# A change to a kernel

A Trainium2 kernel in raw Bass. Each change is traced through the code before it is run; then its result is given, and at the end why.

## The inputs

From the reference program:

~~~python
D_MODEL = 1024
BATCH = 1
SEQ = 512
DEPTH = 2
GRID_W = 64
CTX_LEN = 256
EPS = 1e-6
N_MIXERS = 3
POOL_SLOT, ATTN_SLOT, SGU_SLOT = 0, 1, 2
N_POOL_LAYERS = len(range(POOL_SLOT, DEPTH, N_MIXERS))
N_ATTN_LAYERS = len(range(ATTN_SLOT, DEPTH, N_MIXERS))
N_SGU_LAYERS = len(range(SGU_SLOT, DEPTH, N_MIXERS))
CTX_LAST_READER = max([i for i in range(DEPTH) if i % N_MIXERS == ATTN_SLOT], default=-1)
POOL_WINDOWS = (2, 4, 8, 16)
POOL_GROUPS = len(POOL_WINDOWS)
POOL_CH = D_MODEL // POOL_GROUPS
HEAD_DIM = 64
N_Q_HEADS = D_MODEL // HEAD_DIM
N_KV_HEADS = 4
Q_PER_KV = N_Q_HEADS // N_KV_HEADS
Q_DIM = N_Q_HEADS * HEAD_DIM
KV_DIM = N_KV_HEADS * HEAD_DIM
QKV_DIM = Q_DIM + 2 * KV_DIM
ROPE_THETA = 10000.0
ROPE_AXIS_DIM = HEAD_DIM // 2
Q_BLOCK = 128
CHUNK = 128
SGU_WIDTH = D_MODEL
SGU_CH = 128
SGU_GROUPS = SGU_WIDTH // SGU_CH
N_EXPERT_GROUPS = 4
EXPERTS_PER_GROUP = 4
N_EXPERTS = N_EXPERT_GROUPS * EXPERTS_PER_GROUP
TOPK_IN_GROUP = 2
D_EXPERT = 256
def setup_inputs(seed=0):
    out = dict(first_inputs(seed))
    for name, value in second_inputs(seed + 1).items():
        if name != "x":
            out[name + "_2"] = value
    return out
def setup_inputs(seed=0):
    import zlib
    import numpy as np
    out = dict(_drawn_inputs(seed))
    spreads = {}
    factors = {'norm1_g': 4.539,
     'pool_ls': 3.415,
     'attn_qg': 8.0,
     'attn_kg': 8.0,
     'moe_brg': 20.754,
     'moe_bre': 37.401,
     'norm2_g': 6.733,
     'pool_b': 3.188,
     'ffn_conv_b_2': 20.933,
     'norm_gains_2': 4.614}
    for name, (base, spread) in spreads.items():
        noise = np.random.default_rng([zlib.crc32(name.encode()), seed]).standard_normal(out[name].shape)
        drawn = base * np.exp(spread * noise) if base else spread * noise
        out[name] = __import__('jax').numpy.asarray(drawn.astype(out[name].dtype))
    for name, factor in factors.items():
        out[name] = (out[name] * factor).astype(out[name].dtype)
    return out
~~~

## The kernel

This version passes the check below. Parts that the changes do not touch are left out, as marked.

~~~python
import numpy as np
# ... lines 2 to 7 stand in the diff
ALU = mybir.AluOpType
ACT = mybir.ActivationFunctionType
AX = mybir.AxisListType
NB0, NB1 = 27, 23
EPS = 1e-6
NEG = -1e30
CELL = 2048
CELLS = 9
VEC = {}
CST = {}
def _lay(table, names):
    at = 0
    for name, n in names:
        table[name] = (at, n)
        at += n
    return at
NVEC = _lay(VEC, [("cc", 16), ("bmod", 96), ("n1g", 16), ("n2g", 16), ("poolb", 8), ("poolls", 8),
                  ("qg", 1), ("kg", 1), ("ng", 64), ("convw", 264), ("convb", 88), ("wr", 320), ("br", 2)])
# ... lines 26 to 29 left out
def build(nc, A):
    def phase(n):
        PHASES.append((n,int(nc.get_next_instruction_name().split('-')[1])))
    class Mark:
        def __init__(self, sem, key, val):
            self.sem, self.key, self.val = sem, key, val
    class Engine:
        def __init__(self, eng, name):
            self.eng, self.name, self.sem, self.n, self.seen = eng, name, nc.alloc_semaphore("s_" + name), 0, {}
        def w(self, *marks):
            for m in marks:
                if m is not None and self.seen.get(m.key, 0) < m.val:
                    self.eng.wait_ge(m.sem, m.val)
                    self.seen[m.key] = m.val
            return self
        def d(self, ins):
            ins.then_inc(self.sem, 1)
            self.n += 1
            return Mark(self.sem, self.name, self.n)
        def last(self):
            return Mark(self.sem, self.name, self.n)
    class Dma:
        def __init__(self, name):
            self.sem, self.name, self.n = nc.alloc_semaphore("d_" + name), "d_" + name, 0
        def d(self, ins):
            ins.then_inc(self.sem, 16)
            self.n += 16
            return Mark(self.sem, self.name, self.n)
# ... lines 58 to 60 left out
    pe, dve, act, pool = (Engine(nc.tensor, "pe"), Engine(nc.vector, "dve"), Engine(nc.scalar, "act"),
                          Engine(nc.gpsimd, "pool"))
    sp = Engine(nc.sync, "sp")
    T, V, S, G, Y = nc.tensor, nc.vector, nc.scalar, nc.gpsimd, nc.sync
    def join(*extra):
# ... lines 66 to 86 stand in the diff
    def VC(name, i=0, n=None):
        a, m = VEC[name]
        return vec[:, a + i:a + i + (m - i if n is None else n)]
    def W(off, *shape):
        n = 1
        for s in shape:
            n *= s
        assert off + n <= NW, (off, shape)
        v = work[:, off:off + n]
        names = "abcd"[:len(shape)]
        if len(shape) > 1:
            v = v.rearrange("p (%s) -> p %s" % (" ".join(names), " ".join(names)),
                            **{c: s for c, s in zip(names[1:], shape[1:])})
        return v
    def view(base, off, *shape):
        n = 1
        for s in shape:
            n *= s
        v = base[:, off:off + n]
        names = "abcd"[:len(shape)]
        if len(shape) > 1:
            v = v.rearrange("p (%s) -> p %s" % (" ".join(names), " ".join(names)),
# ... lines 109 to 114 stand in the diff
    class Unit:
        def __init__(self, src, n, reg=None):
            k = -(-n // CELL)
# ... lines 118 to 126 stand in the diff
                cell_free[i] = None
            self.ap = ring[:, self.c * CELL:self.c * CELL + n]
            self.m = cell_sem[self.c].next()
            sp_list.append((waits, self.ap, src, cell_sem[self.c].sem, reg))
        def v(self, *shape):
            return view(ring, self.c * CELL, *shape)
# ... lines 133 to 139 stand in the diff
    m_v = d_v.d(S.dma_start(vec[:, :], A["vec"]))
    m_c = d_c.d(S.dma_start(cst[:, :], A["cst"]))
    m_sc = dve.d(V.memset(sc[:, :, :], 0.0))
    m_sc = act.w(m_v, m_sc).d(S.activation(sc[:, :, 0:2], VC("cc").rearrange("p (k s) -> p k s", s=2), ACT.Silu))
    for e in (pe, dve, act, pool):
        e.w(m_c, m_v)
    xm, hm = [[[] for _ in range(8)] for _ in range(2)], [[] for _ in range(8)]
    def load_x():
        for X, src, q, s in ((XL, "xT", d_x, 0), (XC, "ctxT", d_xc, 1)):
            m = q.next()
            sp_list.append(([], X[:, :, :], A[src].rearrange("(c p) n -> p c n", p=128), q.sem, None))
            for c in range(8):
                xm[s][c] = [m]
    ident = C("ident")
    identb = sb("identb", 128, BF16)
    negm = sb("negm", 512, BF16)
# ... lines 156 to 160 left out
    def adaln_step(layer, n, b):
# ... lines 162 to 174 left out
        cols = PS[:, b, 128:256].rearrange("p (j s) -> p j s", s=32)[:, :, 0:2]
        bias = VC("bmod", layer * 48 + 4 * n, 4).unsqueeze(2).to_broadcast([128, 4, 2])
        bank[b] = [dve.w(m).d(V.tensor_tensor(mod[:, layer, 4 * n:4 * n + 4, :], cols, bias, ALU.add))]
# ... lines 178 to 191 left out
    sq_use, rs_use, sq_n = [None] * 4, [None, None], [0]
    def rstd(src, n, s, ready):
        phase('rstd')
        G = n // 128
# ... lines 196 to 209 left out
        bank[s] = [m]
# ... lines 211 to 219 left out
    def modulated(layer, k, out, streams, rs_=None):
        if rs_ is None:
            rs_ = {s: stats(s) for s in streams}
        marks = {}
        dve.w(pe.last(), act.last(), dve.last())
        for s in streams:
# ... lines 226 to 228 left out
            for c in range(8):
                o = out(c, s)
                m1 = dve.w(m).d(V.scalar_tensor_tensor(
# ... lines 232 to 238 left out
    HL = HB[:, 0:4096].rearrange("p (c n) -> p c n", n=512)
    def pool_mixer(rs_, filler):
        phase('pool_mixer')
        PH = HB[:, :].rearrange("p (c n) -> p c n", n=800)
        pads = [PH[:, :, 0:8], PH[:, :, 520:536], PH[:, :, 792:800]]
        for a in pads:
            mz = dve.d(V.memset(a, 0.0))
# ... lines 246 to 251 left out
        for g in range(4):
            h = 1 << g
            src = PH[:, 2 * g:2 * g + 2, :]
# ... lines 255 to 258 left out
            for st in range(g + 1):
                d = 1 << st
                dst = (Sa, Sb)[st % 2]
                m = dve.w(m).d(V.tensor_tensor(dst[:, :, 0:n - d], src[:, :, 0:n - d], src[:, :, d:n], ALU.add))
                n -= d
                src = dst
            dve.w(m)
            for s, (a, o, L) in enumerate(((8, 0, 512), (536, 512, 256))):
# ... lines 267 to 270 left out
                for at, t, k in ((0, 0, h), (8, L - h + 1, h - 1)):
# ... lines 272 to 274 left out
                    m1 = dve.d(V.tensor_tensor(tmp, src[:, :, a - h + t:a - h + t + k],
# ... lines 276 to 279 left out
            for mo in range(2):
                c = 2 * g + mo
                for s, (o, L, X) in enumerate(((0, 512, XL), (512, 256, XC))):
                    b = 2 + (2 * c + s) % 4
                    pe.w(*bank[b])
                    for k in range(2):
                        i = mm(PS[:, b, 0:L], w[:, g, k, mo * 128:(mo + 1) * 128], PT[:, 2 * g + k, o:o + L],
                               k == 0, k == 1)
                    mp = pe.d(i)
                    y = W(9600 + (s * 2 + c % 2) * 512, L)
                    ma = act.w(mp, prev).d(S.activation(y, PS[:, b, 0:L], ACT.Identity,
                                                        scale=plv[:, 0, c, s:s + 1], bias=plv[:, 1, c, s:s + 1]))
# ... lines 292 to 296 left out
        u.free(pe.last())
    XS, YS = A["xs"], A["ys"]
    d_xs0 = Dma("xs0")
    d_sc = [Dma(f"sc{i}") for i in range(12)]
# ... lines 301 to 309 stand in the diff
        m = dve.w(*after).d(V.memset(z, 0.0))
        act.w(m)
        zero_mark.append(d_xs0.d(S.dma_start(XS.rearrange("(b p) n -> p b n", p=128),
                                             z.unsqueeze(1).to_broadcast([128, NB0, 1024]))))
    def moe(layer, nt, NB, filler):
        phase('moe')
        streams = (0, 1) if nt == 6 else (0,)
        H = HT if nt == 6 else HL
        mh = modulated(layer, 1, lambda c, s: H[:, c, 0:512] if s == 0 else H[:, c, 512:768], streams)
        htok = W(0, 6, 1024)
        mt = []
        lt = W(6144, 768)
        segs = ((0, 512, 4), (512, 256, 5))[:len(streams)]
        wr = VC("wr", layer * 160, 160).rearrange("p (k e) -> p k e", e=20)
# ... lines 324 to 347 left out
        at = [6912]
# ... lines 349 to 357 left out
        L = new(nt, 20)
        chain = [dve.w(m_l).d(V.tensor_copy(L, PS[:, 6, 0:nt * 20].rearrange("p (t e) -> p t e", e=20)))]
        bank[6] = [chain[0]]
# ... lines 361 to 383 left out
        step(V.scalar_tensor_tensor(out=e2, in0=O1, scalar=-3e38, in1=ein, op0=ALU.mult, op1=ALU.add))
# ... lines 385 to 420 left out
        bank[4] = bank[5] = [chain[0]]
# ... lines 422 to 454 left out
        def load(b):
            q = d_xs[b % 3]
            m = q.next()
            sp_list.append(([*sc_marks, xs_use.get(b - 3)], xs[b % 3], XS[b * 128:(b + 1) * 128, :], q.sem, None))
# ... lines 459 to 489 left out
        def down(b):
# ... lines 491 to 499 left out
            ms = []
            for hf in range(2):
# ... lines 502 to 506 left out
                dst = yb[b % 2][:, hf * 512:(hf + 1) * 512]
                if hf:
                    mk = dve.w(m, y_use.get(b - 2)).d(V.tensor_copy(dst, PS[:, k, :]))
                else:
                    mk = act.w(m, y_use.get(b - 2)).d(S.activation(dst, PS[:, k, :], ACT.Copy))
# ... lines 512 to 536 left out
        use = [None, None]
        tm = []
        for t in range(nt):
            gm = []
            pool.w(use[t % 2])
            for i in range(2):
                n = 2 * (t % 2) + i
                gm.append(d_ga[n].d(G.indirect_dma_start(
                    gb[n], None, YS[:, :], bass.IndirectOffsetOnAxis(slot[:, i, t:t + 1].bitcast(U32), 0))))
            n = 2 * (t % 2)
            m = dve.w(gm[0]).d(V.tensor_scalar(ytok[:, t, :], gb[n], gate[:, 0, t:t + 1], None, ALU.mult))
            use[t % 2] = dve.w(gm[1], m).d(V.scalar_tensor_tensor(
                out=ytok[:, t, :], in0=gb[n + 1], scalar=gate[:, 1, t:t + 1], in1=ytok[:, t, :],
                op0=ALU.mult, op1=ALU.add))
            tm.append(use[t % 2])
        for c in range(8):
            for s in streams:
                X, ts_ = ((XL, range(4)), (XC, range(4, 6)))[s]
                b = (c % 2) * 2 + s
                pe.w(*bank[b], *[tm[t] for t in ts_])
                for i, t in enumerate(ts_):
                    q = T.transpose(PS[:, b, i * 128:(i + 1) * 128], ytok[:, t, c * 128:(c + 1) * 128], ident)
                m = pe.d(q)
                n = len(ts_) * 128
                bank[b] = [dve.w(m).d(V.scalar_tensor_tensor(
                    out=X[:, c, :], in0=PS[:, b, 0:n], scalar=mod[:, layer, 40 + c, s:s + 1], in1=X[:, c, :],
# ... lines 563 to 569 stand in the diff
        st = W(o + 1536 + 3072, 2, 2, 3)
        p_use, t_use, pm, tmk = [None, None], {}, {}, {}
        rot = [0]
        def chain(u, h):
            p, t = units_[u]
            m = scores(p, t, h)
            s3 = PS[:, 2 * h:2 * h + 2, :].rearrange("p a n -> p (a n)")[:, 0:768]
            x = st[:, u % 2, h, :]
            P = Pb[h]
            if bias is not None:
                b1, b2 = bias(p, t, h)
# ... lines 581 to 585 left out
            m2 = act.w(m1, p_use[h]).d(S.activation(P, s3, ACT.Exp, bias=x[:, 0:1], accum_out=x[:, 1:2]))
# ... lines 587 to 590 left out
        def turn(u, h):
            mk = []
            for i in range(2):
# ... lines 594 to 600 left out
                dst = Tb[u % 2][h][:, 3 * i:3 * i + 3, :].rearrange("p a n -> p (a n)")
                if i == 0:
                    k = act.w(m, t_use.get(u - 2)).d(S.activation(dst, PS[:, b, 0:384], ACT.Copy))
                else:
                    k = dve.w(m, t_use.get(u - 2)).d(V.tensor_copy(dst, PS[:, b, 0:384]))
                bank[b] = [k]
                mk.append(k)
            p_use[h] = m
            tmk[(u, h)] = mk
        def pv(u):
            p, t = units_[u]
            if t == 0:
                pe.w(*bank[6])
            pe.w(*tmk[(u, 0)], *tmk[(u, 1)])
            for n in range(6):
                for h in range(2):
                    i = mm(PS[64 * h:64 * h + 64, 6, t * 128:(t + 1) * 128], values(p, t, n, h), Tb[u % 2][h][:, n, :],
# ... lines 618 to 630 stand in the diff
                chain(u + 1, 1)
            pv(u)
    d_rope = Dma("rope")
    def attention():
        phase('attention')
        mh = modulated(1, 0, lambda c, s: HT[:, c, 0:512] if s == 0 else HT[:, c, 512:768], (0, 1))
        Q = W(0, 8, 512)
        K = W(4096, 4, 768)
        Vt = W(7168, 6, 256)
        rope = W(8704, 2, 512)
        m_rope = d_rope.d(S.dma_start(rope, A["rope"]))
        o = 9728
        sq = [W(o + i * 512, 512) for i in range(2)]
        rr = [W(o + 1024 + i * 512, 512) for i in range(2)]
        kn = [W(o + 2048 + i * 512, 512) for i in range(2)]
        t1 = [W(o + 3072 + i * 512, 512) for i in range(2)]
        qs = W(o + 4096, 1)
        mz = dve.d(V.memset(K, 0.0))
        mq = dve.d(V.tensor_scalar(qs, VC("qg"), 0.125, None, ALU.mult))
        count = [0]
        hold = {}
        def head_norm(m, b, n, g, with_rope, outs):
# ... lines 653 to 657 left out
            m2 = pe.d(mm(PS[:, 2 + i, 0:n], C("blk"), sq[i][:, 0:n], True, True))
# ... lines 659 to 684 left out
        for c in range(2):
            for s, (a, n) in enumerate(((0, 512), (512, 256))):
# ... lines 687 to 692 left out
                mk = head_norm(m, s, n, VC("kg"), s == 0, [(K[pr, h, a:a + n], pr) for pr, h in halves])
# ... lines 694 to 702 left out
        for n in range(2):
# ... lines 704 to 706 left out
            for j in range(4):
# ... lines 708 to 712 left out
                mk = head_norm(m, b, 512, qs, True, [(Q[:, 4 * n + j, :], slice(0, 128))])
            u.free(m)
        join()
        OT = HL
        def scores(p, t, h):
            kv = 2 * (p // 4) + h
            pe.w(*bank[2 * h], *bank[2 * h + 1])
            q = Q[:, p, t * 128:(t + 1) * 128]
            mm(PS[:, 2 * h, :], q, K[:, kv, 0:512], True, True)
            return pe.d(mm(PS[:, 2 * h + 1, 0:256], q, K[:, kv, 512:768], True, True))
        def values(p, t, n, h):
# ... lines 724 to 730 stand in the diff
            u = Unit(A["wo"][n], 4096)
            w = u.v(8, 512)
            pe.w(u.m)
            for j in range(4):
                c, b = 4 * n + j, j % 2
                pe.w(*bank[b])
                for k in range(8):
                    i = mm(PS[:, b, :], w[:, k, j * 128:(j + 1) * 128], OT[:, k, :], k == 0, k == 7)
                m = pe.d(i)
                bank[b] = [dve.w(m).d(V.scalar_tensor_tensor(
                    out=XL[:, c, :], in0=PS[:, b, :], scalar=mod[:, 1, 16 + c, 0:1], in1=XL[:, c, :],
# ... lines 742 to 761 stand in the diff
        R, m = rstd(lambda c: HL[:, c, :], 512, 0, hm)
        for c in range(8):
            t = sq[:, c % 2, :]
            dve.w(m, an_use[c % 2], sq_use[c % 2])
            m1 = dve.d(V.scalar_tensor_tensor(
                out=t, in0=HL[:, c, :], scalar=VC("ng", (i * 4 + n) * 8 + c, 1), in1=R,
                op0=ALU.mult, op1=ALU.mult))
            y = t
            if permuted:
                y = y.rearrange("p (r l) -> p l r", r=4)
                x = XL[:, c, :].rearrange("p (l r) -> p l r", r=4)
            else:
                x = XL[:, c, :]
# ... lines 775 to 801 stand in the diff
        for i in range(2):
            for h in range(2):
# ... lines 804 to 847 stand in the diff
            i2 = j % 2
            q, k = q2[i2], k2[i2][h]
            pe.w(*qk_m[j], *bank[b0], *bank[b0 + 1], *bank[b0 + 2])
            for n in range(4):
                s = slice(n * 128, n * 128 + 128)
# ... lines 853 to 856 left out
            qk_use[j] = m
            z = PS[:, b0:b0 + 3, :].rearrange("p a n -> p (a n)")[:, 0:1280]
            t, s_ = Tz[h], Sp[h]
            m1 = act.w(m, tz_use.get(h)).d(S.activation(t, z, ACT.Abs))
            m1 = act.w(m1).d(S.activation(t, t, ACT.Exp, scale=-1.0))
            m1 = act.w(m1).d(S.activation(t, t, ACT.Ln, bias=1.0))
            m2 = dve.w(m1, sp_use.get(h)).d(V.scalar_tensor_tensor(out=s_, in0=z, scalar=0.0, in1=t, op0=ALU.max,
# ... lines 864 to 868 left out
        def sums(j, h):
# ... lines 870 to 883 left out
            sp_use[h] = m
# ... lines 885 to 889 left out
            a_m[h] = (m1,)
        def pv(j):
            pe.w(mV, *a_m[0], *a_m[1], *bank[7])
            o = [PS[64 * h:64 * h + 64, 7, :] for h in range(2)]
            def v(n, h):
                return Vt[:, n, (2 * j + h) * 64:(2 * j + h) * 64 + 64]
            for n in range(4):
                for h in range(2):
                    mm(o[h][:, n * 128:n * 128 + 128], v(n, h), Tz[h][:, n * 128:n * 128 + 128], n == 0, False)
            for n, a, c, L in ((0, 512, 128, 384), (1, 1024, 256, 256), (2, 896, 384, 128)):
                for h in range(2):
# ... lines 901 to 907 stand in the diff
            head(j, 1)
            if j + 1 < 8:
                qk(j + 1)
# ... lines 911 to 923 stand in the diff
        m1 = d_tab.d(S.dma_start(oh[0:33, :], A["onehot"]))
        m2 = d_tab.d(S.dma_start(rel[0:33, :], A["rel"]))
        pe.w(m2)
        b = 0
        at = 0
        ms = []
        for g, n in ((0, 1792), (1, 256), (2, 256)):
            for c in range(0, n, 512):
                L = min(512, n - c)
                pe.w(*bank[b])
                m = pe.d(mm(PS[0:8, b, 0:L], rel[0:33, g * 8:g * 8 + 8], oh[0:33, at:at + L], True, True))
                ms.append(act.w(m).d(S.activation(tb[0:8, g, c:c + L], PS[0:8, b, 0:L], ACT.Copy)))
                bank[b] = [ms[-1]]
                at += L
                b += 1
        TAB = A["tab"]
        act.w(ms[-1])
        at = 0
        for g, n in ((0, 1792), (1, 256), (2, 256)):
            m_tab = d_tab.d(S.dma_start(TAB[:, at:at + n], tb[0:8, g, 0:n]))
            at += n
        join(m_tab)
        Vt = W(0, 3, 4, 512)
# ... lines 947 to 1036 stand in the diff
                for s in range(2):
# ... lines 1038 to 1049 stand in the diff
                                                                 bias=VC("convb", i * 44 + ch, 1)))
                    for tap in (1, 0):
                        d = 2 - tap
                        m = dve.w(m, mp).d(V.scalar_tensor_tensor(
                            out=y[:, d:512], in0=PS[:, b, 0:512 - d], scalar=cw(tap), in1=y[:, d:512],
                            op0=ALU.mult, op1=ALU.add))
                    bank[b] = [m]
# ... lines 1057 to 1075 stand in the diff
    load_x()
    for n in range(4, 9):
        adaln_step(0, n, 6 + n % 2)
    rs_ = {s: stats(s) for s in range(2)}
    for n in range(9, 12):
# ... lines 1081 to 1087 left out
        for n in range(8, 12):
            adaln_step(1, n, 7)
        adaln_end(1)
    pool_mixer(rs_, early)
# ... lines 1092 to 1097 stand in the diff
    ffn(1)
    d_out = Dma("out")
    for q in range(2):
        act.w(*[m for c in range(4 * q, 4 * q + 4) for m in xm[0][c]])
        m = d_out.d(S.dma_start(A["out"].rearrange("(c p) n -> p c n", p=128)[:, 4 * q:4 * q + 4, :],
                                XL[:, 4 * q:4 * q + 4, :]))
    act.w(m)
    for waits, dst, src, sem, reg in sp_list:
        sp.w(*waits)
        if reg is not None:
            table, b, mk = reg
            sp.w(mk)
            r = Y.value_load(table[0:1, b:b + 1], min_val=0, max_val=31)
            src = src[bass.ds(r, 1), :, :].rearrange("a p n -> (a p) n")
        Y.dma_start(dst, src).then_inc(sem, 16)
def _cols(v):
    return np.ascontiguousarray(np.asarray(v).reshape(-1, 128).T)
def _tiles(w, n):
    K, N = w.shape
    return np.ascontiguousarray(w.reshape(K // 128, 128, N // n, n).transpose(2, 1, 0, 3).reshape(N // n, 128, -1))
# ... lines 1118 to 1181 left out
def kernel(**inputs):
    import concourse.bacc as _bacc
    from concourse.bass_utils import run_bass_kernel_spmd as _run
    I = {k: np.asarray(v) for k, v in inputs.items()}
# ... lines 1186 to 1210 left out
    sbqk = sbw[:, 0:2].transpose(0, 2, 1, 3).reshape(1024, 2048)
    dw = I["dil_w_qkv_2"][0].reshape(1024, 3, 3, 4, 128)
    dqk = dw[:, 0:2].transpose(0, 3, 2, 1, 4).reshape(1024, 3072)
    wg = np.concatenate([I["moe_wg"], I["moe_wu"]], -1).reshape(32, 8, 128, 512).transpose(0, 2, 1, 3)
    wd = I["moe_wd"].reshape(32, 2, 128, 1024).transpose(0, 2, 1, 3)
    fu = I["ffn_w_up_2"].reshape(2, 1024, 2, 22, 128).transpose(0, 1, 3, 2, 4).reshape(2, 1024, 5632)
    fd = I["ffn_w_down_2"]
    arrays = {
        "vec": vec, "cst": cst, "rope": rope, "onehot": onehot,
        "rel": np.concatenate([I["rel_bias_2"], np.ones((1, 24), np.float32)]),
        "xT": I["x"][0].T, "ctxT": I["ctx"][0].T,
        "wmod": np.stack([_tiles(I["w_mod"][i], 512) for i in range(2)]),
        "poolw": I["pool_w"][0].reshape(4, 2, 128, 256).transpose(2, 0, 1, 3).reshape(128, 2048),
        "wkv": _tiles(wqkv[:, 1024:], 512)[0], "wq": _tiles(wq, 512), "wo": _tiles(wo, 512),
        "wexp": np.concatenate([wg.reshape(32, 128, 4096), wd.reshape(32, 128, 2048)], -1),
        "sbv": _tiles(sbw[:, 2].reshape(1024, 1024), 512), "sbqk": _tiles(sbqk, 512),
        "sbo": _tiles(I["sb_w_o_2"][0], 512),
# ... lines 1228 to 1234 stand in the diff
    A = {k: nc.dram_tensor("in_" + k, list(v.shape), F32, kind="ExternalInput").ap() for k, v in arrays.items()}
    A["out"] = nc.dram_tensor("out_x", [1024, 512], F32, kind="ExternalOutput").ap()
    A["xs"] = nc.dram_tensor("xs", [NB0 * 128, 1024], F32, kind="Internal").ap()
    A["ys"] = nc.dram_tensor("ys", [NB0 * 128, 1024], F32, kind="Internal").ap()
    A["tab"] = nc.dram_tensor("tab", [8, 2304], F32, kind="Internal").ap()
    build(nc, A)
    r = _run(nc, [{"in_" + k: v for k, v in arrays.items()}], core_ids=[0])
    return np.ascontiguousarray(r.results[0]["out_x"].T)[None]
~~~

## The check

Each version is built for the chip and then run in the instruction-level simulator with its race detector on. The run must end, and the outputs must be finite and agree with the reference within bounds. A version can fail by a data race, a semaphore race, a deadlock, NaN or inf, wrong values, a read of memory that it has not written, or a refusal by the build. The simulator fills memory that was never written with NaN and refuses most reads of bytes that still belong to an earlier tile.

## Change 1, to the kernel above

~~~diff
--- before.py
+++ after.py
@@ -2,6 +2,7 @@
 import concourse.bass as bass
 from concourse import mybir
 F32 = mybir.dt.float32
+F32R = mybir.dt.float32r
 BF16 = mybir.dt.bfloat16
 I32 = mybir.dt.int32
 U32 = mybir.dt.uint32
@@ -66,21 +67,35 @@
         marks = [e.last() for e in (pe, dve, act, pool)]
         for e in (pe, dve, act, pool):
             e.w(*[m for m in marks if m.val], *extra)
+    where, top = {}, [16512]
+    def place(name, shape, dt, offset=None):
+        if offset is None:
+            n = 2 if dt == BF16 else 4
+            for k in shape[1:]:
+                n *= k
+            offset, top[0] = top[0], top[0] + n + -n % 32
+            assert top[0] <= 229344, (name, top[0])
+        where[name] = offset
+        return nc.alloc_sbuf_tensor_at(name, shape, dt, offset=offset)
     def sb(name, n, dt=F32):
-        return nc.alloc_sbuf_tensor(name, [128, n], dt)
+        return place(name, [128, n], dt)
     cst, vec = sb("cst", NCST), sb("vec", NVEC)
-    XL, XC = nc.alloc_sbuf_tensor("XL", [128, 8, 512], F32), nc.alloc_sbuf_tensor("XC", [128, 8, 256], F32)
-    HB = sb("HB", 6400)
+    XL = place("XL", [128, 8, 512], F32)
+    XH = sb("XH", 8448)
+    XC, HB = XH[:, 0:2048].rearrange("p (c n) -> p c n", n=256), XH[:, 2048:8448]
     ring = sb("ring", CELL * CELLS)
-    mod = nc.alloc_sbuf_tensor("mod", [128, 2, 48, 2], F32)
-    aff = nc.alloc_sbuf_tensor("aff", [128, 2, 2, 8, 2], F32)
-    plv = nc.alloc_sbuf_tensor("plv", [128, 2, 8, 2], F32)
-    sc = nc.alloc_sbuf_tensor("sc", [128, 8, 32], F32)
-    adrow = nc.alloc_sbuf_tensor("adrow", [128, 2, 128], F32)
-    sq = nc.alloc_sbuf_tensor("sq", [128, 4, 512], F32)
-    rs = nc.alloc_sbuf_tensor("rs", [128, 2, 128], F32)
-    NW = 15384
+    mod = place("mod", [128, 2, 48, 2], F32)
+    aff = place("aff", [128, 2, 2, 8, 2], F32)
+    plv = place("plv", [128, 2, 8, 2], F32)
+    sc = place("sc", [128, 8, 32], F32)
+    adrow = place("adrow", [128, 2, 128], F32)
+    sq = place("sq", [128, 4, 512], F32)
+    rs = place("rs", [128, 2, 128], F32)
+    NW = 15984
     work = sb("work", NW)
+    HS = place("HS", [128, 8, 2, 512], F32R, where["XH"])
+    RS = place("RS", [128, 5, 2, 1024], F32R, where["ring"] + 4 * CELL * 4)
+    OR = place("OR", [128, 8, 512], F32R, where["work"] + 4096 * 4)
     PS = nc.alloc_psum_tensor("PS", [128, 8, 512], F32)
     def C(name):
         return cst[:, CST[name][0]:CST[name][0] + CST[name][1]]
@@ -109,6 +124,7 @@
                             **{c: s for c, s in zip(names[1:], shape[1:])})
         return v
     cell_free = [[] for _ in range(CELLS)]
+    ring_cells = [CELLS]
     cell_sem = [Dma(f"ring{i}") for i in range(CELLS)]
     sp_list = []
     ring_at = [0]
@@ -118,9 +134,10 @@
             at = ring_at[0]
             if k == 3:
                 at += -at % 3
-            if at % CELLS + k > CELLS:
-                at += CELLS - at % CELLS
-            self.c, self.k = at % CELLS, k
+            R = ring_cells[0]
+            if at % R + k > R:
+                at += R - at % R
+            self.c, self.k = at % R, k
             ring_at[0] = at + k
             waits = [m for i in range(self.c, self.c + k) for m in cell_free[i]]
             for i in range(self.c, self.c + k):
@@ -133,7 +150,25 @@
         def free(self, *marks):
             for i in range(self.c, self.c + self.k):
                 cell_free[i] = list(marks)
+    piece_n, piece_cells = [0], [5]
+    class Piece:
+        def __init__(self, src, ready):
+            self.i = piece_n[0] % piece_cells[0]
+            piece_n[0] += 1
+            old = cell_free[4 + self.i]
+            cell_free[4 + self.i] = None
+            a = src.shape[1]
+            self.hi, self.lo = [RS[:, self.i, x, :].rearrange("p (a n) -> p a n", a=a) for x in range(2)]
+            m = act.w(ready, *old).d(S.activation(self.hi, src, ACT.Copy))
+            self.m = dve.w(m, ready, *old).d(V.tensor_tensor(self.lo, src, self.hi.bitcast(F32), ALU.subtract))
+            self.read = (m, self.m)
+        def free(self, *marks):
+            cell_free[4 + self.i] = list(marks)
     bank = [[] for _ in range(8)]
+    def mm3(out, l, r, start, stop):
+        mm(out, l[0], r[0], start, False)
+        mm(out, l[0], r[1], False, False)
+        return mm(out, l[1], r[0], False, stop)
     def mm(out, l, r, start, stop):
         return T.matmul(out, l, r, start=start, stop=stop, skip_group_check=True)
     d_c, d_v, d_x, d_xc = Dma("c"), Dma("v"), Dma("x"), Dma("xc")
@@ -301,9 +336,9 @@
     d_xs = [Dma(f"xs_{i}") for i in range(3)]
     d_ys = [Dma(f"ys_{i}") for i in range(2)]
     d_ga = [Dma(f"ga{i}") for i in range(4)]
-    blk = nc.alloc_sbuf_tensor("blk", [128, 32], I32)
-    slot = nc.alloc_sbuf_tensor("slot", [128, 2, 6], I32)
-    gate = nc.alloc_sbuf_tensor("gate", [128, 2, 6], F32)
+    blk = place("blk", [128, 32], I32)
+    slot = place("slot", [128, 2, 6], I32)
+    gate = place("gate", [128, 2, 6], F32)
     zero_mark = []
     def clear_slots(after):
         z = W(NW - 1024, 1024)
@@ -563,7 +598,7 @@
                     op0=ALU.mult, op1=ALU.add))]
                 xm[s][c] = bank[b]
     xs_done = []
-    def softmax_units(units_, scores, bias, values, o, finish):
+    def softmax_units(units_, scores, bias, values, o, finish, before=None):
         phase('softmax_units')
         Pb = [W(o + i * 768, 768) for i in range(2)]
         Tb = [[W(o + 1536 + (2 * i + h) * 768, 6, 128) for h in range(2)] for i in range(2)]
@@ -618,13 +653,17 @@
                            n == 0, n == 5)
             t_use[u] = pe.d(i)
             if t == 3:
-                bank[6] = [finish(p, t_use[u])]
+                bank[6] = finish(p, t_use[u])
         N = len(units_)
+        if before is not None:
+            before(0)
         chain(0, 0)
         chain(0, 1)
         for u in range(N):
             turn(u, 0)
             if u + 1 < N:
+                if before is not None:
+                    before(u + 1)
                 chain(u + 1, 0)
             turn(u, 1)
             if u + 1 < N:
@@ -724,7 +763,7 @@
             kv = 2 * (p // 4) + h
             return Vt[:, n, kv * 64:kv * 64 + 64]
         def finish(p, m):
-            return act.w(m).d(S.activation(OT[:, p, :], PS[:, 6, :], ACT.Copy))
+            return [act.w(m).d(S.activation(OT[:, p, :], PS[:, 6, :], ACT.Copy))]
         softmax_units([(p, t) for p in range(8) for t in range(4)], scores, None, values, 9728, finish)
         join()
         for n in range(2):
@@ -742,20 +781,55 @@
                     op0=ALU.mult, op1=ALU.add))]
                 xm[0][c] = bank[b]
             u.free(m)
-    def normed(i, n, out):
+    def normed(i, n, permuted):
         phase('normed')
         R, m = stats(0)
-        dve.w(pe.last(), act.last(), dve.last())
+        ready = [m, pe.last(), act.last(), dve.last()]
+        ts = [None] * 8
+        def rest(c):
+            hm[c] = [act.w(ts[c], *ready).d(S.activation(HS[:, c, 0, :], sq[:, c % 4, :], ACT.Copy))]
+            hm[c].append(dve.w(*hm[c]).d(V.tensor_tensor(HS[:, c, 1, :], sq[:, c % 4, :],
+                                                         HS[:, c, 0, :].bitcast(F32), ALU.subtract)))
+            sq_use[c % 4] = hm[c][1]
         for c in range(8):
-            x, r = XL[:, c, :], R
-            o = out(c)
-            if len(o.shape) == 3:
-                x = x.rearrange("p (l r) -> p r l", r=4)
-                r = R.rearrange("p (l r) -> p r l", r=4)
-            m = dve.w(m).d(V.scalar_tensor_tensor(out=o, in0=x, scalar=VC("ng", (i * 4 + n) * 8 + c, 1), in1=r,
-                                                  op0=ALU.mult, op1=ALU.mult))
-            hm[c] = [m]
-        bank[2] = [m]
+            x, r, o = XL[:, c, :], R, sq[:, c % 4, :]
+            if permuted:
+                x, r = x.rearrange("p (l r) -> p r l", r=4), r.rearrange("p (l r) -> p r l", r=4)
+                o = o.rearrange("p (r l) -> p r l", r=4)
+            dve.w(*ready, sq_use[c % 4])
+            ts[c] = dve.d(V.scalar_tensor_tensor(out=o, in0=x, scalar=VC("ng", (i * 4 + n) * 8 + c, 1), in1=r,
+                                                 op0=ALU.mult, op1=ALU.mult))
+            if c:
+                rest(c - 1)
+        rest(7)
+        bank[2] = [ts[7]]
+    def hs(k, cols=slice(0, 512)):
+        return HS[:, k, 0, cols], HS[:, k, 1, cols]
+    def project(u, a, b):
+        p = Piece(u.v(8, 512)[:, :, a:a + 128], u.m)
+        pe.w(p.m, *bank[b])
+        for k in range(8):
+            pe.w(*hm[k])
+            i = mm3(PS[:, b, :], (p.hi[:, k, :], p.lo[:, k, :]), hs(k), k == 0, k == 7)
+        m = pe.d(i)
+        p.free(m)
+        return m, p.read
+    def project_rows(u, dst):
+        for q in range(4):
+            p = Piece(u.v(8, 512)[:, 2 * q:2 * q + 2, :], u.m)
+            for kk in range(2):
+                k = 2 * q + kk
+                pe.w(p.m, *hm[k])
+                for t in range(4):
+                    if k == 0:
+                        pe.w(*bank[4 + t])
+                    i = mm3(PS[:, 4 + t, :], hs(k, slice(t * 128, t * 128 + 128)), (p.hi[:, kk, :], p.lo[:, kk, :]),
+                            k == 0, k == 7)
+            m = pe.d(i)
+            p.free(m)
+        u.free(*p.read)
+        for t in range(4):
+            bank[4 + t] = [act.w(m).d(S.activation(dst(t), PS[:, 4 + t, :], ACT.Copy))]
     an_use = [None, None]
     def add_normed(i, n, permuted):
         phase('add_normed')
@@ -775,27 +849,37 @@
             xm[0][c] = [dve.w(m1).d(V.tensor_tensor(x, x, y, ALU.add))]
             an_use[c % 2] = sq_use[c % 2] = xm[0][c][0]
         bank[2] = [m1]
-    def project_out(name, kc, src):
+    def project_out(name, kc, src, om):
         phase('project_out')
         per = 1 if kc == 4 else 2
         for n in range(per):
             u = Unit(A[name][n] if per == 2 else A[name], 4096)
             w = u.v(kc, 4096 // kc)
-            pe.w(u.m)
-            for j in range(8 // per):
-                c, b = 8 // per * n + j, j % 2
-                pe.w(*bank[b])
-                for k in range(kc):
-                    i = mm(PS[:, b, :], w[:, k, j * 128:(j + 1) * 128], src[:, k, :], k == 0, k == kc - 1)
-                m = pe.d(i)
-                hm[c] = bank[b] = [act.w(m).d(S.activation(HL[:, c, :], PS[:, b, :], ACT.Copy))]
-            u.free(m)
+            L = 1024 // kc
+            for a in range(0, 4096 // kc, L):
+                p = Piece(w[:, :, a:a + L], u.m)
+                for j in range(L // 128):
+                    c = 8 // per * n + a // 128 + j
+                    b = c % 2
+                    pe.w(p.m, *bank[b])
+                    s = slice(j * 128, j * 128 + 128)
+                    for k in range(kc):
+                        pe.w(*om[k])
+                        i = mm3(PS[:, b, :], (p.hi[:, k, s], p.lo[:, k, s]), src(k), k == 0, k == kc - 1)
+                    m = pe.d(i)
+                    hm[c] = bank[b] = [act.w(m).d(S.activation(HL[:, c, :], PS[:, b, :], ACT.Copy))]
+                p.free(m)
+            u.free(*p.read)
+    def two_parts(hi, lo, src, *ready):
+        m = act.w(*ready).d(S.activation(hi, src, ACT.Copy))
+        return [m, dve.w(m).d(V.tensor_tensor(lo, src, hi.bitcast(F32), ALU.subtract))]
     def stick():
         phase('stick')
-        normed(0, 0, lambda c: HL[:, c, :])
+        piece_cells[0] = 3
+        normed(0, 0, False)
         Vt = W(0, 4, 1024)
-        OT = W(4096, 8, 512)
-        q2 = [XC[:, 2 * i:2 * i + 2, :].rearrange("p a n -> p (a n)") for i in range(2)]
+        OL = RS[:, 3:5, :, :].rearrange("p a b n -> p (a b n)").rearrange("p (a n) -> p a n", n=512)
+        q2 = [sq[:, i, :] for i in range(2)]
         k2 = [[W(8192 + (2 * i + h) * 512, 512) for h in range(2)] for i in range(2)]
         Tz = [W(10240 + h * 1280, 1280) for h in range(2)]
         Sp = [W(12800 + h * 1280, 1280) for h in range(2)]
@@ -804,44 +888,28 @@
                 mz = dve.d(V.memset(k2[i][h], 0.0))
         for n in range(2):
             u = Unit(A["sbv"][n], 4096)
-            w = u.v(8, 512)
-            pe.w(u.m)
-            for t in range(4):
-                b = 6 + t % 2
-                pe.w(*bank[b])
-                for k in range(8):
-                    pe.w(*hm[k])
-                    i = mm(PS[:, b, :], HL[:, k, t * 128:(t + 1) * 128], w[:, k, :], k == 0, k == 7)
-                m = pe.d(i)
-                bank[b] = [act.w(m).d(S.activation(Vt[:, t, n * 512:(n + 1) * 512], PS[:, b, :], ACT.Copy))]
-            u.free(m)
+            project_rows(u, lambda t: Vt[:, t, n * 512:(n + 1) * 512])
         mV = act.last()
         unit = [None]
-        qk_m, qk_use, a_m, tz_use, sp_use = {}, {}, {}, {}, {}
+        qk_m, qk_use, a_m, tz_use, sp_use, om = {}, {}, {}, {}, {}, {}
+        ol_free = cell_free[7] + cell_free[8]
         def qk(j):
             if j % 2 == 0:
                 unit[0] = Unit(A["sbqk"][j // 2], 4096)
             u = unit[0]
-            w = u.v(8, 512)
             o = (j % 2) * 256
             i2 = j % 2
-            pe.w(u.m, *bank[6])
-            for k in range(8):
-                i = mm(PS[:, 6, :], w[:, k, o:o + 128], HL[:, k, :], k == 0, k == 7)
-            m = pe.d(i)
-            mq = act.w(m, qk_use.get(j - 2)).d(S.activation(q2[i2], PS[:, 6, :], ACT.Copy, scale=0.125))
+            m, rd = project(u, o, 6)
+            mq = act.w(m, qk_use.get(j - 2), *sq_use).d(S.activation(q2[i2], PS[:, 6, :], ACT.Copy, scale=0.125))
             bank[6] = [mq]
-            pe.w(mq)
-            for k in range(8):
-                i = mm(PS[:, 6, :], w[:, k, o + 128:o + 256], HL[:, k, :], k == 0, k == 7)
-            m = pe.d(i)
+            m, rd = project(u, o + 128, 6)
             ms = [mq]
             for h in range(2):
                 pr = slice(64 * h, 64 * h + 64)
                 ms.append(dve.w(m, mz, qk_use.get(j - 2)).d(V.tensor_copy(k2[i2][h][pr, :], PS[pr, 6, :])))
             bank[6] = ms
             if j % 2:
-                u.free(m)
+                u.free(*rd)
             qk_m[j] = ms
         def head(j, h):
             b0 = 3 * h
@@ -901,7 +969,7 @@
                     i = mm(o[h][:, c:c + L], v(n, h), Tz[h][:, a:a + L], False, n == 2)
             m = pe.d(i)
             tz_use[0] = tz_use[1] = m
-            bank[7] = [act.w(m).d(S.activation(OT[:, j, :], PS[:, 7, :], ACT.Copy))]
+            bank[7] = om[j] = two_parts(OR[:, j, :], OL[:, j, :], PS[:, 7, :], m, *(ol_free if j == 0 else []))
         qk(0)
         for j in range(8):
             head(j, 0)
@@ -911,13 +979,16 @@
             sums(j, 0)
             sums(j, 1)
             pv(j)
-        join()
-        project_out("sbo", 8, OT)
+        for i in range(2):
+            sq_use[i] = qk_use[7]
+        project_out("sbo", 8, lambda k: (OR[:, k, :], OL[:, k, :]), om)
+        cell_free[7] = cell_free[8] = [pe.last()]
         add_normed(0, 1, False)
     d_tab, d_raw = Dma("tab"), Dma("raw")
     def dilated():
         phase('dilated')
-        normed(1, 0, lambda c: HL[:, c, :].rearrange("p (r l) -> p r l", r=4))
+        piece_cells[0] = 2
+        normed(1, 0, True)
         oh = W(0, 2304)
         tb = W(2304, 3, 1792)
         rel = W(2304 + 5376, 24)
@@ -947,90 +1018,99 @@
         q3 = W(6144, 3, 512)
         k3 = W(7680, 3, 2, 512)
         raw = view(sq[:, :, :].rearrange("p a n -> p (a n)"), 0, 9, 128)
+        ZB = view(sq[:, :, :].rearrange("p a n -> p (a n)"), 1152, 2, 2, 128)
+        ZA = view(ring, 6 * CELL, 2, 7, 128)
         o = 10752
-        OT = XC[:, :, :].rearrange("p a n -> p (a n)").rearrange("p (a n) -> p a n", n=512)
-        Z = HB[:, 4096:6400].rearrange("p (h s l) -> p h s l", h=2, l=128)
+        OT = [RS[:, 3 + i, :, :].rearrange("p b n -> p (b n)").rearrange("p (a n) -> p a n", n=512) for i in range(2)]
         mz = dve.d(V.memset(k3, 0.0))
         for g in range(3):
             u = Unit(A["dilv"][g], 4096)
-            w = u.v(8, 512)
-            pe.w(u.m)
-            for t in range(4):
-                b = 6 + t % 2
-                pe.w(*bank[b])
-                for k in range(8):
-                    pe.w(*hm[k])
-                    i = mm(PS[:, b, :], HL[:, k, t * 128:(t + 1) * 128], w[:, k, :], k == 0, k == 7)
-                m = pe.d(i)
-                bank[b] = [act.w(m).d(S.activation(Vt[:, g, t, :], PS[:, b, :], ACT.Copy))]
-            u.free(m)
+            project_rows(u, lambda t: Vt[:, g, t, :])
         unit = [None]
-        raw_use = [None]
-        for j in range(4):
+        raw_use = [list(sq_use)]
+        k_use, z_use, om = [None], [list(cell_free[6])], {}
+        cell_free[6] = None
+        ot_free = cell_free[7] + cell_free[8]
+        raw_m = [None]
+        zm = {}
+        def fetch(j, h):
+            src = bass.AP(TAB.tensor, (2 * j + h) * 2304, [[1, 128], [256, 9], [1, 128]])
+            pool.w(m_tab, *raw_use[0])
+            raw_m[0] = d_raw.d(G.dma_start(raw, src))
+        def flip(j, h):
+            for i, (s0, ns, dst) in enumerate(((0, 4, ZA[:, h, 0:4, :]), (4, 3, ZA[:, h, 4:7, :]), (7, 2, ZB[:, h, :, :]))):
+                pe.w(raw_m[0], *bank[i % 3])
+                m = pe.d(mm(PS[:, i % 3, 0:ns * 128], C("flip"), raw[:, s0:s0 + ns, :].rearrange("p s l -> p (s l)"),
+                            True, True))
+                mf = dve.w(m, *z_use[0]).d(V.tensor_copy(dst.rearrange("p s l -> p (s l)"), PS[:, i % 3, 0:ns * 128]))
+                bank[i % 3] = [mf]
+            zm[h] = mf
+            raw_use[0] = [m]
+            if (j, h) != (3, 1):
+                fetch(j + h, 1 - h)
+        def before(u):
+            if u % 4:
+                return
+            j = u // 4
             for g in range(3):
                 n = 3 * j + g
                 if n % 2 == 0:
                     unit[0] = Unit(A["dilqk"][n // 2], 4096)
-                u = unit[0]
-                w = u.v(8, 512)
+                u_ = unit[0]
                 a = (n % 2) * 256
                 for qk in range(2):
                     b = 4 + qk
-                    pe.w(u.m, *bank[b])
-                    for k in range(8):
-                        i = mm(PS[:, b, :], w[:, k, a + qk * 128:a + qk * 128 + 128], HL[:, k, :], k == 0, k == 7)
-                    m = pe.d(i)
+                    m, rd = project(u_, a + qk * 128, b)
                     if qk == 0:
-                        bank[b] = [act.w(m).d(S.activation(q3[:, g, :], PS[:, b, :], ACT.Copy, scale=0.125))]
+                        bank[b] = [act.w(m, k_use[0]).d(S.activation(q3[:, g, :], PS[:, b, :], ACT.Copy, scale=0.125))]
+                        kq[0] = bank[b]
                     else:
                         for h in range(2):
                             pr = slice(64 * h, 64 * h + 64)
-                            mk = dve.w(m, mz).d(V.tensor_copy(k3[pr, g, h, :], PS[pr, b, :]))
+                            mk = dve.w(m, mz, k_use[0]).d(V.tensor_copy(k3[pr, g, h, :], PS[pr, b, :]))
                         bank[b] = [mk]
+                        kq[0] = kq[0] + [mk]
                 if n % 2:
-                    u.free(m)
-            for h in range(2):
-                src = bass.AP(TAB.tensor, (2 * j + h) * 2304, [[1, 128], [256, 9], [1, 128]])
-                act.w(raw_use[0])
-                mr = d_raw.d(S.dma_start(raw, src))
-                pe.w(mr)
-                for i, (s0, ns) in enumerate(((0, 4), (4, 4), (8, 1))):
-                    pe.w(*bank[i])
-                    m = pe.d(mm(PS[:, i, 0:ns * 128], C("flip"), raw[:, s0:s0 + ns, :].rearrange("p s l -> p (s l)"),
-                                True, True))
-                    mf = dve.w(m).d(V.tensor_copy(Z[:, h, s0:s0 + ns, :].rearrange("p s l -> p (s l)"),
-                                                  PS[:, i, 0:ns * 128]))
-                    bank[i] = [mf]
-                raw_use[0] = m
-            join()
-            def scores(p, t, h):
-                pe.w(*bank[2 * h], *bank[2 * h + 1])
-                s = slice(t * 128, (t + 1) * 128)
-                mm(PS[:, 2 * h, :], q3[:, 0, s], k3[:, 0, h, :], True, True)
-                mm(PS[:, 2 * h + 1, 0:128], q3[:, 1, s], k3[:, 1, h, s], True, False)
-                return pe.d(mm(PS[:, 2 * h + 1, 128:256], q3[:, 2, s], k3[:, 2, h, s], False, True))
-            def bias(p, t, h):
-                return (Z[:, h, 3 - t:7 - t, :].rearrange("p s l -> p (s l)"),
-                        Z[:, h, 7:9, :].rearrange("p s l -> p (s l)"))
-            def values(p, t, n, h):
-                g, c = ((0, n) if n < 4 else (n - 3, t))
-                return Vt[:, g, c, (2 * p + h) * 64:(2 * p + h) * 64 + 64]
-            def finish(p, m):
-                return act.w(m).d(S.activation(OT[:, p, :], PS[:, 6, :], ACT.Copy))
-            softmax_units([(j, t) for t in range(4)], scores, bias, values, o, finish)
-            join()
-        project_out("dilo", 4, OT)
+                    u_.free(*rd)
+                if g:
+                    flip(j, g - 1)
+        kq = [None]
+        def scores(p, t, h):
+            pe.w(*bank[2 * h], *bank[2 * h + 1], *kq[0])
+            s = slice(t * 128, (t + 1) * 128)
+            mm(PS[:, 2 * h, :], q3[:, 0, s], k3[:, 0, h, :], True, True)
+            mm(PS[:, 2 * h + 1, 0:128], q3[:, 1, s], k3[:, 1, h, s], True, False)
+            k_use[0] = pe.d(mm(PS[:, 2 * h + 1, 128:256], q3[:, 2, s], k3[:, 2, h, s], False, True))
+            return k_use[0]
+        def bias(p, t, h):
+            dve.w(zm[h])
+            return (ZA[:, h, 3 - t:7 - t, :].rearrange("p s l -> p (s l)"),
+                    ZB[:, h, :, :].rearrange("p s l -> p (s l)"))
+        def values(p, t, n, h):
+            g, c = ((0, n) if n < 4 else (n - 3, t))
+            return Vt[:, g, c, (2 * p + h) * 64:(2 * p + h) * 64 + 64]
+        def finish(p, m):
+            om[p] = two_parts(OT[0][:, p, :], OT[1][:, p, :], PS[:, 6, :], m, *(ot_free if p == 0 else []))
+            z_use[0] = [dve.last()]
+            return om[p]
+        fetch(0, 0)
+        softmax_units([(j, t) for j in range(4) for t in range(4)], scores, bias, values, o, finish, before)
+        cell_free[6] = [dve.last()]
+        for i in range(4):
+            sq_use[i] = dve.last()
+        project_out("dilo", 4, lambda k: (OT[0][:, k, :], OT[1][:, k, :]), om)
+        cell_free[7] = cell_free[8] = [pe.last()]
         add_normed(1, 1, True)
     def ffn(i):
         phase('ffn')
-        normed(i, 2, lambda c: HL[:, c, :])
+        piece_cells[0] = 5
+        normed(i, 2, False)
         F = W(0, 22, 512)
+        fm, f_use = {}, {}
         gu = [[W(11264 + (2 * k + s) * 512, 512) for s in range(2)] for k in range(2)]
         use = {}
         for n in range(11):
             u = Unit(A["ffnu"][i, n], 4096)
-            w = u.v(8, 512)
-            pe.w(u.m)
             for jj in range(2):
                 j = 2 * n + jj
                 ms = []
@@ -1038,12 +1118,7 @@
                     b = (2 * j + s) % 4
                     ch = 22 * s + j
                     y = gu[j % 2][s]
-                    pe.w(*bank[b])
-                    for k in range(8):
-                        pe.w(*hm[k])
-                        q = mm(PS[:, b, :], w[:, k, jj * 256 + s * 128:jj * 256 + s * 128 + 128], HL[:, k, :],
-                               k == 0, k == 7)
-                    mp = pe.d(q)
+                    mp, rd = project(u, jj * 256 + s * 128, b)
                     def cw(tap):
                         return VC("convw", (i * 3 + tap) * 44 + ch, 1)
                     m = act.w(mp, use.get(j - 2)).d(S.activation(y, PS[:, b, :], ACT.Identity, scale=cw(2),
@@ -1057,19 +1132,33 @@
                     ms.append(m)
                 g, uu = gu[j % 2]
                 m = act.w(ms[0]).d(S.activation(g, g, ACT.Silu))
-                use[j] = dve.w(m, ms[1]).d(V.tensor_tensor(F[:, j, :], g, uu, ALU.mult))
-            u.free(mp)
-        join()
+                fm[j] = use[j] = dve.w(m, ms[1]).d(V.tensor_tensor(F[:, j, :], g, uu, ALU.mult))
+            u.free(*rd)
+        up = pe.last()
+        for k in range(22):
+            if k % 4 == 0:
+                L = min(4, 22 - k)
+                u = Unit(A["ffnd"][i][:, k * 1024:(k + L) * 1024], L * 1024)
+            p = Piece(u.v(L, 1024)[:, k % 4:k % 4 + 1, :], u.m)
+            f = (HS[:, k % 8, 0, :], HS[:, k % 8, 1, :])
+            m2 = two_parts(*f, F[:, k, :], fm[k], up, f_use.get(k - 8))
+            pe.w(p.m, *m2)
+            for c in range(8):
+                if k == 0:
+                    pe.w(*bank[c])
+                s = slice(c * 128, c * 128 + 128)
+                q = mm3(PS[:, c, :], (p.hi[:, 0, s], p.lo[:, 0, s]), f, k == 0, k == 21)
+                if k == 21:
+                    hm[c] = [pe.d(q)]
+            m = f_use[k] = pe.d(q) if k < 21 else hm[7][0]
+            p.free(m)
+            if k % 4 == L - 1:
+                u.free(*p.read)
         for c in range(8):
-            u = Unit(A["ffnd"][i, c], 2816)
-            w = u.v(22, 128)
-            b = 4 + c % 2
-            pe.w(u.m, *bank[b])
-            for k in range(22):
-                q = mm(PS[:, b, :], w[:, k, :], F[:, k, :], k == 0, k == 21)
-            m = pe.d(q)
-            u.free(m)
-            hm[c] = bank[b] = [act.w(m).d(S.activation(HL[:, c, :], PS[:, b, :], ACT.Copy))]
+            if c % 2:
+                hm[c] = bank[c] = [dve.w(m, *hm[c]).d(V.tensor_copy(HL[:, c, :], PS[:, c, :]))]
+            else:
+                hm[c] = bank[c] = [act.w(m, *hm[c]).d(S.activation(HL[:, c, :], PS[:, c, :], ACT.Copy))]
         add_normed(i, 3, False)
     for n in range(4):
         adaln_step(0, n, 6 + n % 2)
@@ -1092,6 +1181,7 @@
     moe(0, 6, NB0, late)
     attention()
     moe(1, 4, NB1, None)
+    ring_cells[0], ring_at[0] = 4, 0
     stick()
     ffn(0)
     dilated()
@@ -1228,7 +1318,7 @@
         "dilv": _tiles(dw[:, 2].reshape(1024, 1536), 512), "dilqk": _tiles(dqk, 512),
         "dilo": _tiles(I["dil_w_o_2"][0], 1024)[0],
         "ffnu": np.stack([_tiles(fu[i], 512) for i in range(2)]),
-        "ffnd": np.stack([_tiles(fd[i], 128) for i in range(2)]),
+        "ffnd": fd.reshape(2, 22, 128, 1024).transpose(0, 2, 1, 3).reshape(2, 128, 22528),
     }
     arrays = {k: np.ascontiguousarray(v) for k, v in arrays.items()}
     nc = _bacc.Bacc("TRN2", target_bir_lowering=False, num_devices=1)
~~~

### Trace

1. Hunks in order.
- `F32R` is added.
- `place` sets SBUF offsets by hand from 16512. `XH` holds `XC` and `HB`, `NW` becomes 15984, and `HS`, `RS`, `OR` are float32r aliases over `XH`, ring cells 4-8 and `work`.
- `Unit` wraps at `ring_cells[0]`. `Piece` splits weights into hi/lo parts in cells 4-8, and `mm3` sums three products.
- `softmax_units` gains `before`, and `finish` returns a list.
- `normed`, `project`, `project_rows`, `project_out` use the split operands.
- `stick`: `OL` in cells 7-8, `q2` in `sq`.
- `dilated`: `raw` and `ZB` in `sq`, `ZA` in cell 6, `OT` in cells 7-8, DMA on Pool, joins removed.
- `ffn`: the down projection runs over 8 banks. `ffnd` is relaid, and the ring is reset to 4 cells.

2. Space, in bytes: XL 16384, XH 33792, ring 73728, work 63936, sq 8192, vec 900 floats padded to 3616. mod, aff, plv, sc, adrow and rs add 4224; blk, slot, gate add 256; identb and negm add 1280. That is 205408, and with 16512 it is 221920. The assert stops at 229344, leaving 7424 bytes, or 1856 floats, for `cst`. `NCST` stands in an omitted line, so the total cannot be formed. Only `NW` grew, by 2400 bytes.

3. Aliases. `HS` is 8*2*512 = 8192 of XH's 8448 floats, so it covers `XC` and `HL` (2048..6144). Does a live `HL` get overwritten? `normed` takes `ready = [m, pe.last(), act.last(), dve.last()]` and both writers wait on it, so earlier `HL` readers are done. In the other direction, `project_out` writes `HL` after `m`, a PE mark later than every `hs(k)` matmul; the PSUM page says matmuls complete in program order. `XC` is last used in moe layer 0. `RS` piece i is 2*1024 floats, exactly cell 4+i. `OR` covers work 4096..8192, between `Vt` (0..4096) and `k2` (8192).

4. `Piece` life. `old = cell_free[4 + self.i]` must never be None. Each caller frees a piece before making the next. With `piece_cells` 3 the slots are cells 4-6 and `OL` has 7-8. With 2 they are 4-5, `ZA` has 6 and `OT` has 7-8. `cell_free[6] = None` is restored by `cell_free[6] = [dve.last()]` before ffn(1) goes back to five. `dve.w(m, ready, *old)` follows the Act write, so `p.m` alone covers both halves for PE. `u.free(*p.read)` lists the last piece's reads; Act and DVE semaphores count each engine's earlier reads as well.

5. Ring of four. Two-cell units alternate 0-1 and 2-3. `dilqk` units open at even n=3j+g and free at odd n, ending at n=11. The ffn down units for k=0,4,..,16 have L=4 and two cells. At k=20 L=2, 2048 floats, one cell, and `k % 4 == L - 1` is met at k=21. A load waits only on marks already issued, so no cycle forms.

6. Shapes. `project`: [8,128]. `project_rows`: [2,512]. `project_out` with kc=8 takes L=128 and c=4n+a/128; with kc=4 it takes L=256 and c=a/128+j, up to 7. ffn: [1,1024]. All are 1024 floats. `ffnd` transposed to [p, k, 1024] matches `F[:, k, :]` as the moving operand.

7. Legality. Every float32r matmul operand is written under a float32r name: hi by `S.activation`, lo by `V.tensor_tensor`. In `stick` and `dilated`, `two_parts` gives DVE one PSUM and one SBUF input, within the PSUM page's limit of one PSUM tensor. DVE waits for the Act mark, so the two engines do not read the bank together.

8. `normed`, `sq` rotation. At c=4 `ts[4]` writes `sq[0]` after `sq_use[0] = hm[0][1]`, set by `rest(0)` at c=1. That mark follows the Act read. At c=7 slot 3 waits for `hm[3][1]`. `rest(7)` runs after the loop, so all eight `hm` are set.

9. `stick`. `q2` writes wait on `*sq_use` and `qk_use.get(j - 2)`. Afterwards slots 0 and 1 carry `qk_use[7]`. The first `OL` write is by DVE after the Act mark, which waited for `ol_free`. `project_out` waits on `om[k]`, both marks, in place of the join.

10. `dilated`, first trip. `fetch(0,0)` waits for `m_tab` and the four `sq_use` marks, covering `raw` (sq 0..1152). `flip` sets `raw_use` to its last PE mark and fetches (0,1), then (1,0); only (3,1) fetches nothing. `d_raw` has one DMA in flight at a time. `before(0)` fills q3, k3, ZA, ZB ahead of `chain(0,0)`, and `kq[0]` and `zm[h]` are waited on by PE and DVE.

11. `before(4)` runs at u=3 before `pv(3)`, so `finish` has not refreshed `z_use`. Can the flip overwrite ZA while chain(3) still reads it? Lines 581-590 of `chain`, where the banks are released, are left out. The bias readers and the flip copies are DVE instructions, though, with the readers issued first in a strict FIFO; the flip matmul also waits on the bank it fills, one of the score banks. DVE order alone does not close a read followed by a write; the wait on that bank's release, passed on by the flip copy's own wait for the flip matmul, closes it. q3 and k3 wait for `k_use[0]`, the PE mark of chain(3,1), the last reader.

12. ZA window: t=0 reads slots 3..7, t=3 reads 0..4, of 7. ZB is 1152..1664 in `sq`. Softmax's end is 10752+4608+12 = 15372, under `NW`. `project` uses banks 4 and 5, shared with `turn`, through `bank`.

13. `ffn` down. HS slots 0-7 are rewritten after `up`; k=8 waits for `f_use[0]`. Eight groups occupy eight banks, so no `start` clears another's bits. Do the `HL` copies overrun the f parts? Each waits for `m = hm[7][0]`, the last PE mark. Even c goes to Act and odd to DVE, on different banks.

14. Removed joins. `dilated` starts `oh` over old `F` from the Act queue. Act has already waited on `ready`, its own `act.last()` included, in `rest`. `join(m_tab)` still stands before Vt and k3 are written.

15. Arithmetic. hi*hi + hi*lo + lo*hi drops only lo*lo, so precision should stay near fp32.

16. Forecast: no fault is found. The riskiest new access is the flip into `ZA` ahead of `finish`; it closes on `pe.w(raw_m[0], *bank[i % 3])` and on the DVE copy's wait for that matmul. What remains is the unseen `NCST` total and how the build treats overlapping float32r tensors. A pass is expected.

Verdict before the run: it passes the check (chance of passing: 80 in 100).

### Result

The version passed the check.

## Why change 1 passed

A near version produced NaN or inf:

~~~text
NonfiniteError: dt.float32@XH_52_set+2048:[[8448, 128], [1, 512]]_acted has 49024 nonfinite elements, 74.8046875%
~~~

From that version to this one:

~~~diff
--- before.py
+++ after.py
@@ -1040,9 +1040,9 @@
         def flip(j, h):
             for i, (s0, ns, dst) in enumerate(((0, 4, ZA[:, h, 0:4, :]), (4, 3, ZA[:, h, 4:7, :]), (7, 2, ZB[:, h, :, :]))):
-                pe.w(raw_m[0], *bank[6 + i % 2])
-                m = pe.d(mm(PS[:, 6 + i % 2, 0:ns * 128], C("flip"), raw[:, s0:s0 + ns, :].rearrange("p s l -> p (s l)"),
+                pe.w(raw_m[0], *bank[i % 3])
+                m = pe.d(mm(PS[:, i % 3, 0:ns * 128], C("flip"), raw[:, s0:s0 + ns, :].rearrange("p s l -> p (s l)"),
                             True, True))
-                mf = dve.w(m, *z_use[0]).d(V.tensor_copy(dst.rearrange("p s l -> p (s l)"), PS[:, 6 + i % 2, 0:ns * 128]))
-                bank[6 + i % 2] = [mf]
+                mf = dve.w(m, *z_use[0]).d(V.tensor_copy(dst.rearrange("p s l -> p (s l)"), PS[:, i % 3, 0:ns * 128]))
+                bank[i % 3] = [mf]
             zm[h] = mf
             raw_use[0] = [m]
~~~

The riskiest place is the early call to `before(u + 1)`. At u = 3 it runs `flip(1, 0)` and `flip(1, 1)` after `pv(0)` to `pv(2)`, but ahead of `pv(3)` and its `finish`. Bank 6 then holds three finished column blocks, 0 to 383, that nothing has yet copied out.

`bank[6]` still names an older mark, so a wait on it protects nothing. The printed version is safe because flip uses `PS[:, i % 3, ...]`, banks 0 to 2. Those hold scores, which the chain consumes within a turn, and `pe.w(raw_m[0], *bank[i % 3])` waits for their release; the lines that set those marks are left out.

The near version used `6 + i % 2`: pieces 0 and 2 go to bank 6 with start True. The PSUM page says such a matmul overwrites. `pv(3)` rewrites only columns 384 to 511, so `finish` copies bias-table values as attention output.

The message counts 49024 of 65536 elements, which is 383 × 128: one column short of three blocks, if whole columns failed. Its tile is `HL[:, 0, :]`, `project_out`'s first output. How the values became nonfinite is likely the mask entries in the table; the message does not name it.

On a chip. No chip run of this version is shown, and a pass in the simulator leaves that open.

The trace in hindsight. The forecast was right, but no step tested the deciding point. Step 11 saw that "before(4) runs at u=3 before `pv(3)`" and tested only ZA, the score banks, q3 and k3, not the three-quarters-filled bank 6.

Step 3 is false: "`XC` is last used in moe layer 0". `attention` calls `modulated(1, 0, ..., (0, 1))` and fills context columns 512 to 768; that still precedes `stick`, so no harm.

Step 12's "shared with `turn`" rests on left-out lines, as does the release of score banks in step 11; step 2 left `NCST` open. The pass settles the space doubt and, for the simulator, the float32r aliases. Step 5's "Two-cell units alternate 0-1 and 2-3" fails once: the one-cell unit that ends `ffn(0)` takes cell 0, so the first unit of `dilated` takes cells 1-2 and the next wraps to 0-1. It does no harm, because each load waits on `cell_free` of the cells it takes. The other recounts hold.

To carry over. When work for the next unit is moved ahead of the current unit's evacuation, check each PSUM bank it writes for finished columns not yet copied out; a wait on that bank's last recorded mark does not cover them.
